# A change to a kernel

A Trainium2 kernel in raw Bass. Each change is traced through the code before it is run; then its result is given, and at the end why.

## The inputs

From the reference program:

~~~python
D_MODEL = 1024
BATCH = 1
SEQ = 256
DEPTH = 4
N_MIXERS = 3
Q_BLOCK = 128
RMS_EPS = 1e-6
SB_HEADS = 16
SB_HEAD_DIM = D_MODEL // SB_HEADS
S5_GROUP = 16
S5_GROUPS = D_MODEL // S5_GROUP
S5_STATE = 64
S5_DT_MIN = 1e-3
S5_DT_MAX = 1e-1
MLA_HEADS = 16
MLA_NOPE = 64
MLA_ROPE = 32
MLA_V = 64
MLA_Q_RANK = 384
MLA_KV_RANK = 256
ROPE_THETA = 10000.0
D_FF = 2816
N_EXPERTS = 8
TOP_K = 2
D_FF_EXPERT = 1408
N_SB = (DEPTH + 2) // 3
N_S5 = (DEPTH + 1) // 3
N_MLA = DEPTH // 3
N_DENSE = (DEPTH + 1) // 2
N_MOE = DEPTH // 2
kernel_name = 'hybrid_stickbreak_s5_mla_moe_trunk'
~~~

The reference program's inputs, by name, type and shape:

~~~text
x: float32 [1, 256, 1024]
norm_mix: float32 [4, 1024]
norm_ffn: float32 [4, 1024]
final_norm: float32 [1024]
sb_w_qkv: float32 [2, 1024, 3072]
sb_w_o: float32 [2, 1024, 1024]
s5_lambda_re: float32 [1, 64, 64]
s5_lambda_im: float32 [1, 64, 64]
s5_log_dt: float32 [1, 64]
s5_b_re: float32 [1, 64, 64, 16]
s5_b_im: float32 [1, 64, 64, 16]
s5_c_re: float32 [1, 64, 16, 64]
s5_c_im: float32 [1, 64, 16, 64]
s5_d: float32 [1, 1024]
s5_w_glu: float32 [1, 1024, 2048]
mla_w_in: float32 [1, 1024, 672]
mla_q_norm: float32 [1, 384]
mla_w_q_b: float32 [1, 384, 1536]
mla_kv_norm: float32 [1, 256]
mla_w_kv_b: float32 [1, 256, 2048]
mla_w_o: float32 [1, 1024, 1024]
ffn_w_gate_up: float32 [2, 1024, 5632]
ffn_w_down: float32 [2, 2816, 1024]
moe_w_router: float32 [2, 1024, 8]
moe_b_router: float32 [2, 8]
moe_w_gate_up: float32 [2, 8, 1024, 2816]
moe_w_down: float32 [2, 8, 1408, 1024]
~~~

## The kernel

This version passes the check below. Parts that the changes do not touch are left out, as marked.

~~~python
from contextlib import ExitStack
import numpy as np
import concourse.bass as bass
from concourse import mybir
F32 = mybir.dt.float32
F32R = mybir.dt.float32r
U32 = mybir.dt.uint32
I32 = mybir.dt.int32
ALU = mybir.AluOpType
ACT = mybir.ActivationFunctionType
AX = mybir.AxisListType
P = 128
D = 1024
L = 256
TT = L // P
KC = D // P
# ... lines 17 to 31 left out
C_ID, C_POW, C_TRI, C_ONE, C_CAUSAL, C_IOTA, C_LOWER, C_ONES, C_COS, C_SIN, C_SEL = (
# ... lines 33 to 75 left out
        both = (w + P) // 2
# ... lines 77 to 88 left out
def weight_pieces():
    pieces = []
    base = {}
# ... lines 92 to 102 left out
    def mark(name):
        base[name] = len(pieces)
# ... lines 105 to 119 left out
    mark("s5")
# ... lines 121 to 132 left out
    return pieces, base
# ... lines 134 to 139 left out
    for p0, (name, ix, r0, nr, c0, nc_) in enumerate(pieces):
# ... lines 141 to 143 left out
def hybrid_trunk(nc, consts, gain_cols, w_all, x_in, norm_mix, norm_ffn, final_norm, lam_re_in, lam_im_in,
                 log_dt_in, s5_bc, s5_skip, mla_q_norm, mla_kv_norm, w_router,
                 b_router, moe_w_gate_up, moe_w_down, out):
    pieces, base = weight_pieces()
    DCOLS = widths(D)
    GU_D, GU_E = widths(FF), widths(FE)
# ... lines 150 to 152 left out
    with ExitStack() as ctx:
# ... lines 154 to 159 left out
        PS = ctx.enter_context(nc.psum_tensor("PS", [P, 8, 512], F32))
# ... lines 161 to 170 left out
        stat = sb("stat", [P, 4, 4])
# ... lines 172 to 177 left out
        ident = cst[:, C_ID:C_ID + P]
# ... lines 179 to 206 left out
        s5m = stage(("hTf", [P, KC, L], F32), ("mm", [P, 2, 2, L], F32), ("vv_", [P, 2, L], F32), ("zz", [P, 2, L], F32),
# ... lines 208 to 211 left out
        s5g = s5m
# ... lines 213 to 249 left out
        gain_in = sem("gain_in")
# ... lines 251 to 254 left out
        nrm_sq, nrm_ms, nrm_rs, nrm_h = sem("nrm_sq"), sem("nrm_ms"), sem("nrm_rs"), sem("nrm_h")
        nrm_tp, nrm_hi, nrm_lo = sem("nrm_tp"), sem("nrm_hi"), sem("nrm_lo")
# ... lines 257 to 269 left out
        TAB0 = base["s5"] + RAW - 1
# ... lines 271 to 277 left out
        def load_piece(sp, p0, de=0):
            if TAB0 <= p0 < base["moe0"]:
# ... lines 280 to 286 left out
        def split_hi(act, p0, de=0):
            if p0 >= NP:
                return
            n = psize(p0)
            act.wait_ge(raw_in[p0 % RAW], 16 * (p0 // RAW + 1 + (KC // RAW if p0 >= TAB0 else 0))
                        + 16 * (MOE_PIECES // RAW) * de)
            if p0 >= SPL:
                act.wait_ge(w_used, p0 - SPL + 1 + MOE_PIECES * de)
            act.activation(whi[p0 % SPL][:, 0:n], raw[p0 % RAW][:, 0:n], ACT.Copy).then_inc(hi_done, 1)
        def split_lo(dve, p0, de=0):
            if p0 >= NP:
                return
            n = psize(p0)
            dve.wait_ge(hi_done, p0 + 1 + MOE_PIECES * de)
            dve.tensor_tensor(wlo[p0 % SPL][:, 0:n], raw[p0 % RAW][:, 0:n],
                              whi[p0 % SPL][:, 0:n].bitcast(F32), ALU.subtract).then_inc(lo_done, 1)
        FIRST = psize(0) // 2
        def split_first_hi(act):
            act.wait_ge(raw_in[0], 16)
            act.activation(whi[0][:, 0:FIRST], raw[0][:, 0:FIRST], ACT.Copy).then_inc(first_hi, 1)
            act.activation(whi[0][:, FIRST:2 * FIRST], raw[0][:, FIRST:2 * FIRST], ACT.Copy).then_inc(hi_done, 1)
# ... lines 308 to 314 left out
        def piece_ready(pe, p0, de=0):
# ... lines 316 to 322 left out
        def sp_program(sp):
# ... lines 324 to 327 left out
            for p0 in range(base["s5"] + RAW - 1):
# ... lines 329 to 331 left out
                if p0 == base["sb0"] + 8 + SPL + RAW:
                    s5_taps_load(sp, 0)
                    s5_powers_load(sp, 0)
                if p0 == base["sb0"] + 9 + SPL + RAW:
                    s5_taps_store(sp, 0)
                    s5_taps_load(sp, 1)
                    s5_powers_store(sp, 0)
                    s5_powers_load(sp, 1)
                for c in range(1, KC):
                    if p0 == base["dense0"] + ND["g", c] + SPL + RAW:
                        s5_powers_store(sp, c)
                        if c + 1 < KC:
                            s5_powers_load(sp, c + 1)
# ... lines 345 to 352 stand in the diff
            moe_loads(sp, 0)
            for p0 in range(base["mla"], base["moe1"]):
                load_piece(sp, p0)
            moe_loads(sp, 1)
            for t in range(TT):
                sp.wait_ge(nrm_h, TT * WHOLE[8] + t + 1)
                sp.dma_start(out[0].rearrange("(t p) d -> t p d", p=P)[t], h[:, t, :]).then_inc(out_s, 16)
            sp.wait_ge(out_s, 16 * TT)
        def moe_loads(sp, m):
            b = base[f"moe{m}"]
            with sp.Fori(0, NE) as e:
                for s in range(MOE_PIECES):
                    load_piece(sp, b + s, e)
        def x_ready(eng, n, t):
            if n == 0:
                eng.wait_ge(x_in_s[t], 16)
            else:
                eng.wait_ge(x_up, TT * (n - 1) + t + 1)
        STAGES = ["sb0", "dense0", "s5", "moe0", "mla", "dense1", "sb1", "moe1"]
        def held_back(n, count):
# ... lines 373 to 379 stand in the diff
        CHUNK_AT = {0: ((0, 0), (1, 0), (2, 0), (3, 0), (7, 0), (4, 0), (5, 0), (6, 0)),
                    1: AFTER_PROJ, 5: AFTER_PROJ,
                    4: ((4, 0), (5, 0), (6, 0), (7, 0), (2, 0), (3, 0), (4, 1), (5, 1)),
                    6: ((0, 0), (1, 0), (2, 0), (3, 0), (0, 1), (1, 1), (2, 1), (3, 1))}
# ... lines 384 to 389 stand in the diff
        def gain_of(n, k):
            return gain_t[:, n * KC + k:n * KC + k + 1]
        def turn_x(pe, n, ks):
            for k in ks:
                bank, half = CHUNK_AT[n][k]
                if half:
                    k0 = CHUNK_AT[n].index((bank, 0))
# ... lines 397 to 400 left out
                    else:
                        pe.wait_ge(nrm_hi, HI0[n] + k0 // 2 + 1)
                for t in range(TT):
                    i = pe.transpose(PS[:, bank, half * L + t * P:half * L + (t + 1) * P],
                                     x[:, t, k * P:(k + 1) * P], ident)
                i.then_inc(nrm_tp, 1)
        def rows_sq(act, n):
            for t in range(TT):
                x_ready(act, n, t)
                act.activation(h[:, t, :], x[:, t, :], ACT.Square, accum_out=stat[:, 0, t:t + 1])\
                    .then_inc(nrm_sq, 1)
        def sq_most(act, n, t):
            act.activation(JUNK[:, t, 0:MOST], x[:, t, 0:MOST], ACT.Square, accum_out=stat[:, 3, t:t + 1]).then_inc(nrm_sq, 1)
        def sq_last(act, n, t, c0=MOST):
            x_ready(act, n, t)
            act.activation(JUNK[:, t, c0:D], x[:, t, c0:D], ACT.Square, accum_out=stat[:, 0, t:t + 1]).then_inc(nrm_sq, 1)
        def xT_act(act, n, ks):
            for k in ks:
                act.wait_ge(nrm_tp, TP0[n] + k + 1)
                act.activation(xT[:, k, :], chunk(n, k), ACT.Copy).then_inc(nrm_hi, 1)
        def xT_dve(dve, n, ks):
            for k in ks:
                dve.wait_ge(nrm_tp, TP0[n] + k + 1)
                dve.tensor_copy(xT[:, k, :], chunk(n, k)).then_inc(nrm_lo, 1)
        def rows_hi(act, n, t):
            act.wait_ge(nrm_rs, TT * n + t + 1)
            act.activation(mo["hh"][:, t, :], x[:, t, :], ACT.Copy, scale=stat[:, 2, t:t + 1]).then_inc(m_hi, 1)
        def rows_lo(dve, n, t):
            dve.wait_ge(m_hi, TT * (n // 4) + t + 1)
            dve.scalar_tensor_tensor(out=mo["hl"][:, t, :], in0=x[:, t, :], scalar=stat[:, 2, t:t + 1],
                                     in1=mo["hh"][:, t, :].bitcast(F32), op0=ALU.mult, op1=ALU.subtract).then_inc(m_lo, 1)
        def norm_act(act, n):
            if n in ROUTED:
# ... lines 434 to 441 left out
                for p0 in held_back(n, 1 if n == 3 else 2):
                    split_hi(act, p0)
                return
            if n not in WHOLE:
                if n == 0:
                    act.wait_ge(cols_in, 16)
                for k in range(KC):
                    act.wait_ge(nrm_tp, TP0[n] + k + 1)
                    act.activation(hT_hi[:, k, :], chunk(n, k), ACT.Copy, scale=gain_of(n, k)).then_inc(nrm_hi, 1)
                if n == 0:
                    split_first_hi(act)
                if n == 6:
                    split_hi(act, base["sb1"] + 1)
                rows_sq(act, n)
# ... lines 456 to 472 stand in the diff
        def mean_most(dve, ts):
            CHAIN_V[0] += 1
            dve.tensor_scalar(stat[:, 1, ts], stat[:, 3, ts], 1.0 / D, EPS, ALU.mult, ALU.add).then_inc(chain_v, 1)
            dve.wait_ge(chain_v, CHAIN_V[0])
        def mean_last(dve, t):
            dve.scalar_tensor_tensor(out=stat[:, 1, t:t + 1], in0=stat[:, 0, t:t + 1], scalar=1.0 / D,
                                     in1=stat[:, 1, t:t + 1], op0=ALU.mult, op1=ALU.add).then_inc(nrm_ms, 1)
        def norm_dve(dve, n):
            if n in ROUTED:
                xT_dve(dve, n, (5, 7) if n == 3 else (7,))
                dve.wait_ge(nrm_sq, SQ0[n] + SQS[n])
                mean_last(dve, 1)
                return
            if n not in WHOLE:
                for k in range(KC):
                    dve.wait_ge(nrm_hi, HI0[n] + k + 1)
                    dve.scalar_tensor_tensor(out=hT_lo[:, k, :], in0=chunk(n, k), scalar=gain_of(n, k),
                                             in1=hT_hi[:, k, :].bitcast(F32), op0=ALU.mult, op1=ALU.subtract)\
                        .then_inc(nrm_lo, 1)
                if n == 0:
                    split_first_lo(dve)
                mean_sq(dve, n)
                if n in (0, 6):
                    for t in range(TT):
                        dve.wait_ge(nrm_rs, TT * n + t + 1)
                        dve.tensor_scalar(RS_DIAG[:, t, :], ident, stat[:, 2, t:t + 1], None, ALU.mult)\
# ... lines 499 to 504 stand in the diff
                dve.wait_ge(nrm_rs, TT * n + t + 1)
                if t == 0:
                    dve.wait_ge(gain_in, 16 * (WHOLE[n] + 1))
                dve.scalar_tensor_tensor(out=h[:, t, :], in0=x[:, t, :], scalar=stat[:, 2, t:t + 1],
                                         in1=gain[:], op0=ALU.mult, op1=ALU.mult).then_inc(nrm_h, 1)
            for p0 in held_back(n, 2):
                split_lo(dve, p0)
        def norm_pool(pool, n):
            if n == 0:
                pool.wait_ge(cst_in, 16)
            for t in range(TT):
                pool.wait_ge(nrm_ms, TT * n + t + 1)
                pool.tensor_tensor(stat[:, 2, t:t + 1], stat[:, 1, t:t + 1], cst[:, C_POW:C_POW + 1],
                                   ALU.pow).then_inc(nrm_rs, 1)
        def gain_after_sb(pool, a, n):
            pool.wait_ge(at_q, PAIRS * (a + 1))
            pool.wait_ge(at_k, PAIRS * (a + 1))
            pool.dma_start(gain[:], gain_src(n)).then_inc(gain_in, 16)
        def keep_warm(pe, bank, count):
            for _ in range(count):
                pe.matmul(PS[:, bank, :], ident, cst[:, C_IOTA:C_IOTA + 512], start=True, stop=True,
                          skip_group_check=True)
        WARM_BANK = (None, 7, 0, 4, 0, 7, 0, 7, None)
        def norm_pe(pe, n):
            if n == 0:
                pe.wait_ge(cst_in, 16)
                for t in range(TT):
                    pe.wait_ge(x_in_s[t], 16)
                    for k in range(KC):
                        bank = CHUNK_AT[0][k][0]
                        i = pe.transpose(PS[:, bank, t * P:(t + 1) * P], x[:, t, k * P:(k + 1) * P], ident)
                        if t == TT - 1:
                            i.then_inc(nrm_tp, 1)
                return
            if n == 4:
                keep_warm(pe, WARM_BANK[n], 1)
                for t in range(TT):
# ... lines 542 to 556 stand in the diff
            for t in range(TT):
                x_ready(pe, n, t)
            turn_x(pe, n, range(KC))
        def proj_pe(pe, b0, ready, n):
            for i, (c0, w) in enumerate(DCOLS):
                p = b0 + i
                piece_ready(pe, p)
                wp = wpiece(p, KC, w)
# ... lines 565 to 571 left out
        def proj_dve(dve, b0, between=None):
            for i, (c0, w) in enumerate(DCOLS):
# ... lines 574 to 578 left out
                if i < len(DCOLS) - 2:
                    split_lo(dve, b0 + i + SPL)
                    if between:
                        between()
# ... lines 583 to 598 left out
        def routed_proj_dve(dve, b0):
# ... lines 600 to 607 left out
            dve.tensor_scalar(stat[:, 1, 0:1], stat[:, 0, 0:1], 1.0 / D, EPS, ALU.mult, ALU.add).then_inc(nrm_ms, 1)
# ... lines 609 to 618 left out
        def routed_proj_act(act, b0):
            sq_last(act, 7, 0, 0)
            rows_hi(act, 7, 0)
            split_hi(act, b0 + SPL)
            act.wait_ge(x_most, 2)
            sq_most(act, 7, 1)
        def proj_act(act, b0):
            for i in range(len(DCOLS) - 1):
                split_hi(act, b0 + i + SPL)
# ... lines 628 to 674 left out
        def sb_pe(pe, a, n):
            b0 = base[f"sb{a}"]
# ... lines 677 to 753 left out
            for i in range(PAIRS + 2):
                if i < PAIRS:
                    scores(i)
                if i == 1:
                    keep_warm(pe, 7, 2)
# ... lines 759 to 767 left out
        def sb_act(act, a, n):
            b0 = base[f"sb{a}"]
            for i, (c0, w) in enumerate(DCOLS):
                split_hi(act, b0 + i + SPL)
            for i in range(3):
                split_hi(act, b0 + 3 + i + SPL)
            act.wait_ge(nrm_rs, TT * (n + 1))
            for i, (c0, w) in enumerate(DCOLS):
                act.wait_ge(w_used, b0 + 6 + i + 1)
                split_hi(act, b0 + 6 + i + SPL)
                act.activation(VV[:, 0, c0:c0 + w], PS[:, (2 * i) % 4, 0:w], ACT.Copy, scale=stat[:, 2, 0:1])\
# ... lines 779 to 782 left out
            for i in range(PAIRS + 2):
                if i < PAIRS:
# ... lines 785 to 788 left out
                    act.activation(z, z, ACT.Exp, scale=-1.0).then_inc(at_self, 1)
# ... lines 790 to 800 left out
                if i >= 2:
                    k = i - 2
                    act.wait_ge(at_pv, PAIRS * a + k + 1)
                    act.activation(hT_hi[:, k, :], PS[:, 6 + k % 2, 0:L], ACT.Copy).then_inc(at_oh, 1)
# ... lines 805 to 808 left out
        def sb_dve(dve, a, n):
            b0 = base[f"sb{a}"]
# ... lines 811 to 816 left out
            for i, (c0, w) in enumerate(DCOLS):
# ... lines 818 to 822 left out
                split_lo(dve, b0 + i + SPL)
            for i, (c0, w) in enumerate(DCOLS):
# ... lines 825 to 828 left out
                split_lo(dve, b0 + 3 + i + SPL)
            for i, (c0, w) in enumerate(DCOLS):
                dve.wait_ge(w_used, b0 + 6 + i + 1)
                dve.tensor_scalar(VV[:, 1, c0:c0 + w], PS[:, (2 * i + 1) % 4, 0:w], stat[:, 2, 1:2], None, ALU.mult)\
                    .then_inc(at_vd, 1)
                split_lo(dve, b0 + 6 + i + SPL)
# ... lines 835 to 851 left out
            if a == 0:
                s5_taps_dve(dve, 0)
# ... lines 854 to 856 left out
        def sb_pool(pool, a, n):
            def strict(t):
                for j in range(2):
                    v = t[:, j, :].rearrange("p (c q) -> p c q", q=P)[:, 0:3:2, :]
                    last = pool.affine_select(out=v, in_=v, compare_op=ALU.is_gt, fill=0.0, base=0,
# ... lines 862 to 872 left out
        JD = len(GU_D)
# ... lines 874 to 876 left out
        ND, NX = numbered(JD), numbered(len(GU_E))
        def turn_at(j):
            return (4 if j == 1 else 2) * 512
        def dense_pe(pe, f, n):
            b0 = base[f"dense{f}"]
# ... lines 882 to 897 left out
            def last_down(i, half):
                p, kc = b0 + ND["d", i], GU_D[i][1] // P
                if half == 0:
                    piece_ready(pe, p)
                    pe.wait_ge(f_lo, JD * f + i + 1)
                wp = wpiece(p, kc, D)
                for t in range(TT):
                    for c in range(kc):
                        s = slice(c * L + t * P, c * L + (t + 1) * P)
                        last = split3(pe, PS[:, 4 + 2 * t + half, :], (AHI[i % 2][:, s], ALO[i % 2][:, s]),
                                      at(wp, slice(None), c, slice(half * 512, half * 512 + 512)),
                                      False, i == JD - 1 and c == kc - 1)
                    if i == JD - 1 and (half, t) != (1, TT - 1):
# ... lines 911 to 913 left out
            for j in range(JD + 2):
                if j < JD:
                    if j >= 1:
                        pe.wait_ge(f_silu, JD * f + j)
                    gate_or_up("g", j)
                if j == JD:
                    last_down(JD - 2, 0)
                if 1 <= j <= JD:
                    pe.wait_ge(f_mul, JD * f + j)
                    for c in range(GU_D[j - 1][1] // P):
                        for t in range(TT):
                            o = turn_at(j) + c * L + t * P
                            last = pe.transpose(psf[:, o:o + P], ff["act"][:, t, c * P:(c + 1) * P], ident)
                    last.then_inc(f_tp, 1)
                if j == JD:
                    last_down(JD - 2, 1)
                elif j == JD + 1:
                    last_down(JD - 1, 0)
                    last_down(JD - 1, 1)
                elif 2 <= j:
# ... lines 934 to 936 left out
                    pe.wait_ge(f_lo, JD * f + i + 1)
# ... lines 938 to 946 left out
                if j < JD:
                    if j >= 2:
                        pe.wait_ge(f_lo, JD * f + j)
                    gate_or_up("u", j)
        def dense_act(act, f, n):
            b0 = base[f"dense{f}"]
            for j in range(JD + 2):
                if j < JD:
                    p, w = b0 + ND["g", j], GU_D[j][1]
                    act.wait_ge(w_used, p + 1)
                    if j >= 1:
                        act.wait_ge(f_mul, JD * f + j)
                    else:
                        act.wait_ge(nrm_rs, TT * (n + 1))
                    for t in range(TT):
                        i = act.activation(ff["sg"][:, t, 0:w], PS[:, t, 0:w], ACT.Silu, scale=stat[:, 2, t:t + 1])
                    i.then_inc(f_silu, 1)
                    split_hi(act, p + SPL)
                if 1 <= j <= JD:
                    m = GU_D[j - 1][1] // P * L
                    act.wait_ge(f_tp, JD * f + j)
                    act.activation(AHI[(j - 1) % 2][:, 0:m], psf[:, turn_at(j):turn_at(j) + m], ACT.Copy)\
                        .then_inc(f_hi, 1)
                if 2 <= j < JD:
                    split_hi(act, b0 + ND["d", j - 2] + SPL)
                if j < JD - 1:
                    split_hi(act, b0 + ND["u", j] + SPL)
                elif j == JD:
                    split_hi(act, b0 + ND["u", JD - 1] + SPL)
        def dense_dve(dve, f, n):
            b0 = base[f"dense{f}"]
            def low_part(j):
                m = GU_D[j][1] // P * L
                dve.wait_ge(f_hi, JD * f + j + 1)
                dve.tensor_tensor(ALO[j % 2][:, 0:m], psf[:, turn_at(j + 1):turn_at(j + 1) + m],
                                  AHI[j % 2][:, 0:m].bitcast(F32), ALU.subtract).then_inc(f_lo, 1)
            for j in range(JD):
                if f == 0 and j >= 2:
                    s5_taps_dve(dve, j - 1)
                if j >= 1:
                    low_part(j - 1)
                split_lo(dve, b0 + ND["g", j] + SPL)
                if f == 0 and j >= 1:
                    s5_powers_dve(dve, j)
                if j >= 2:
                    split_lo(dve, b0 + ND["d", j - 2] + SPL)
                p, w = b0 + ND["u", j], GU_D[j][1]
                dve.wait_ge(w_used, p + 1)
                dve.wait_ge(f_silu, JD * f + j + 1)
                for t in range(TT):
                    i = dve.scalar_tensor_tensor(out=ff["act"][:, t, 0:w], in0=PS[:, 2 + t, 0:w],
                                                 scalar=stat[:, 2, t:t + 1], in1=ff["sg"][:, t, 0:w],
                                                 op0=ALU.mult, op1=ALU.mult)
                i.then_inc(f_mul, 1)
                if j < JD - 1:
# ... lines 1002 to 1009 stand in the diff
                    if (half, t) == (1, TT - 1):
                        dve.wait_ge(w_used, b0 + 3 * JD)
                    else:
                        dve.wait_ge(f_down, 3 * f + 2 * half + t + 1)
                    i = dve.tensor_tensor(x[:, t, c], x[:, t, c], PS[:, 4 + 2 * t + half, :], ALU.add)
                    if half == 1:
                        i.then_inc(x_up, 1)
# ... lines 1017 to 1020 left out
        s5_gw, s5_ww, s5_cn = sem("s5_gw"), sem("s5_ww"), sem("s5_cn")
# ... lines 1022 to 1101 left out
        def s5_setup_act2(act):
# ... lines 1103 to 1108 left out
            act.activation(row(CO), row(ABS), ACT.Sin, scale=-1.0, bias=cst[0:ST, C_POW + 2:C_POW + 3]).then_inc(s5_a, 1)
        def s5_par_pe(pe):
            pe.wait_ge(s5_rows, 1)
            for q, src in enumerate((MAG, CO, SI, F_RE, F_IM)):
                last = pe.transpose(PS[:, 6, q * ST:(q + 1) * ST], row(src), ident[0:ST, 0:ST])
            last.then_inc(s5_parT, 1)
        def s5_par_act(act):
            act.wait_ge(s5_parT, 1)
            act.activation(s5_par[:].rearrange("p a t -> p (a t)"), PS[:, 6, 0:5 * ST], ACT.Copy)\
# ... lines 1118 to 1175 left out
        def s5_tables_pool(pool):
# ... lines 1177 to 1219 left out
            pool.memset(s5m["decay"][:, :, :, 0:1], 0.0)
            pool.memset(s5m["kb"][:], 0.0)
            glink(pool, pool.memset(s5m["xx"][:], 0.0))
            for c in range(2):
                s5_decay_pool(pool, c).then_inc(s5_dec, 1)
        def s5_decay_pool(pool, c):
            m = s5_par[:, 0, 4 * c:4 * c + 4].rearrange("p (t a) -> p t a", a=1).to_broadcast([P, 4, L // 4 - 1])
            return pool.tensor_copy(s5m["decay"][:, c % 2, :, 1:], m)
# ... lines 1228 to 1231 left out
        def s5_powers_dve(dve, c):
# ... lines 1233 to 1242 left out
            else:
                dve.wait_ge(s5_gw, 16 * c)
# ... lines 1245 to 1248 left out
            pr, pi = (pa[:, 4 * c:4 * c + 4, q, :].rearrange("p r (i a) -> p r i a", a=1).to_broadcast(shape)
                      for q in range(2))
            dve.tensor_copy(o[:, :, :, 0, :], cn_)
            dve.tensor_tensor(o[:, :, 0, 1:5, :], cr, pr, ALU.mult)
            link(dve.tensor_tensor(tmp, ci, pi, ALU.mult))
            dve.tensor_tensor(o[:, :, 1, 1:5, :], cr, pi, ALU.mult)
            link(dve.tensor_tensor(o[:, :, 0, 1:5, :], o[:, :, 0, 1:5, :], tmp, ALU.subtract))
# ... lines 1256 to 1262 stand in the diff
                ins.then_inc(chain_v, 1)
                dve.wait_ge(chain_v, k[0])
            o = ff["g_out"][:, T_W].rearrange("p (n q s) -> p n q s", n=4, q=2)
            tmp, af = ff["g_tmp"][:].rearrange("p (n s) -> p n s", n=4), ff["t_af"]
            bt = ff["t_bt"][:, 0:256].rearrange("p (q a s) -> p q a s", q=2, a=1)
            dve.wait_ge(s5_af, 80 * (c + 1))
            if c >= 1:
                dve.wait_ge(s5_ww, 16 * c)
                dve.wait_ge(s5_gp, c + 1)
# ... lines 1272 to 1279 stand in the diff
        def s5_pe(pe):
            hTf, xx, kb = s5m["hTf"], s5m["xx"], s5m["kb"]
# ... lines 1282 to 1290 stand in the diff
                    for j in range(4):
                        for r in range(4):
                            v = slice(32 * r, 32 * r + 32)
                            last = pe.matmul(PS[:, r, 64 * q:64 * q + 64], w[v, 3 - j, q, :], u[v, :, j],
                                             start=(j == 0), stop=(j == 3), skip_group_check=True)
                last.then_inc(s5_in, 1)
# ... lines 1297 to 1302 stand in the diff
                        last = pe.matmul(PS[32 * r:32 * r + 32, 6, 0:P], b[:, r, q, :],
                                         g[:, r, q, 0:4, :].rearrange("p i o -> p (i o)"), start=(q == 0), stop=(q == 1),
                                         skip_group_check=True)
                last.then_inc(s5_k, 1)
# ... lines 1307 to 1312 stand in the diff
                pe.matmul(o, s5m["dd"][:, c % 2, :], u, start=True, stop=False, skip_group_check=True)
                for d in range(4):
                    last = pe.matmul(by4(o)[:, :, d:4], kb[:, c % 2, d, :], by4(u)[:, :, 0:4 - d], start=False,
                                     stop=False, skip_group_check=True)
                last.then_inc(s5_cv, 1)
            def outputs(c):
                pe.wait_ge(s5_x, c + 1)
# ... lines 1320 to 1335 left out
            b0 = base["s5"]
# ... lines 1337 to 1356 left out
        def s5_act(act):
            act.wait_ge(s5_rd, 32)
            act.wait_ge(s5_dec, 2)
            act.wait_ge(s5_gw, 16 * KC)
            act.wait_ge(s5_ww, 16 * KC)
            for i in range(KC + 2):
                if i >= 2:
# ... lines 1364 to 1367 left out
                    act.activation(s5m["yt"][:, k % 2, :], PS[:, 5 + 2 * (k % 2), 0:L], ACT.Gelu_apprx_tanh)\
                        .then_inc(s5_ge, 1)
                    act.wait_ge(s5_ge, k + 1)
                    act.activation(hT_hi[:, k, :], s5m["yt"][:, k % 2, :], ACT.Copy).then_inc(s5_yh, 1)
                if i < KC:
                    if i >= 2:
                        act.wait_ge(s5_cv, i - 1)
                    act.activation(s5m["dd"][:, i % 2, :], ident, ACT.Copy, scale=dT[:, i:i + 1]).then_inc(s5_dd, 1)
                    act.wait_ge(s5_k, i + 1)
                    for r in range(4):
                        v = slice(32 * r, 32 * r + 32)
# ... lines 1379 to 1384 stand in the diff
                    act.wait_ge(x_most, 1)
                    for t in range(TT):
                        sq_most(act, 3, t)
                split_hi(act, b0 + 2 * i + SPL)
                if i >= 1:
                    act.wait_ge(s5_pr, i)
                if i == 2:
                    act.wait_ge(p_half, 1)
# ... lines 1393 to 1401 left out
                split_hi(act, b0 + 2 * i + 1 + SPL)
        def s5_dve(dve):
            vk = [CHAIN_V[0]]
            def mark(ins):
                vk[0] += 1
                ins.then_inc(chain_v, 1)
                return vk[0]
            def low(k):
                dve.wait_ge(s5_yh, k + 1)
                dve.tensor_tensor(hT_lo[:, k, :], s5m["yt"][:, k % 2, :], hT_hi[:, k, :].bitcast(F32), ALU.subtract)\
# ... lines 1412 to 1419 stand in the diff
                for q in range(2):
                    e = PS[:, 0:4, 64 * q:64 * q + 64].rearrange("p (a r) k -> p a r k", a=1).to_broadcast([P, 2, 4, 64])
                    last = dve.tensor_tensor(mm[:, q].rearrange("p a (r k) -> p a r k", r=4), e, rot, ALU.mult)
                last.then_inc(s5_m, 1)
                dve.wait_ge(s5_m, c + 1)
                n = mark(dve.tensor_tensor(vv[:, 0, :], mm[:, 0, 0, :], mm[:, 1, 1, :], ALU.subtract))
                n2 = mark(dve.tensor_tensor(vv[:, 1, :], mm[:, 0, 1, :], mm[:, 1, 0, :], ALU.add))
                d = decay[:, c % 2].rearrange("p t k -> p (t k)")
                dve.wait_ge(s5_dec, c + 1)
# ... lines 1429 to 1434 stand in the diff
                    n = mark(dve.tensor_tensor(pp[:, q], zq, tab_r(c), ALU.mult))
                if c >= 2:
                    dve.wait_ge(s5_o, c - 1)
                dve.wait_ge(chain_v, n)
                now, then = slice(1, 64), slice(0, 63)
# ... lines 1440 to 1445 stand in the diff
                low(k)
            def link(ins):
                dve.wait_ge(chain_v, mark(ins))
            b0 = base["s5"]
            for i, (c0, w) in enumerate(DCOLS):
                if i == 2:
                    break
                split_lo(dve, b0 + 2 * i + SPL)
# ... lines 1454 to 1465 left out
                split_lo(dve, b0 + 2 * i + 1 + SPL)
# ... lines 1467 to 1491 left out
            for r in range(4):
                src = afd[4 * c + r:4 * c + r + 1].rearrange("a q s -> a (q s)")
                sp.dma_start(ff["t_af"][32 * r:32 * r + 32].rearrange("p n q s -> p (n q s)"),
                             src.to_broadcast([32, 8 * P])).then_inc(s5_af, 16)
        def s5_powers_store(sp, c):
            sp.wait_ge(s5_gp, c + 1)
            sp.dma_start(tabs[c, :, T_G], ff["g_out"][:, T_G]).then_inc(s5_gw, 16)
# ... lines 1499 to 1506 stand in the diff
                if c < RAW:
                    sp.wait_ge(lo_done, base["s5"] + c)
                else:
                    sp.wait_ge(s5_o, c - RAW + 1)
                sp.dma_start(table(c)[:], tabs[c]).then_inc(raw_in[(TAB0 + c) % RAW], 16)
        m_ge, m_ovf = sem("m_ge"), sem("m_ovf")
        m_pe, m_dve = sem("m_pe"), sem("m_dve")
# ... lines 1514 to 1541 left out
        def moe_split(m, e, s):
            b = base[f"moe{m}"]
            return (b + MOE_PIECES * e + s, 0) if type(e) is int else (b + s, e)
        def moe_pe(pe, m, n):
# ... lines 1546 to 1551 left out
            for k in range(KC):
                if k % 2:
                    pe.wait_ge(nrm_lo, LO0[n] + k // 2 + 1)
                else:
                    pe.wait_ge(nrm_hi, HI0[n] + k // 2 + 1)
# ... lines 1557 to 1565 left out
            keep_warm(pe, 0, 2)
# ... lines 1567 to 1574 left out
            keep_warm(pe, 0, 1)
# ... lines 1576 to 1600 left out
            def expert(e, first, last_e, par):
# ... lines 1602 to 1614 left out
                def turn(j):
# ... lines 1616 to 1618 left out
                    for c in range(GU_E[j][1] // P):
                        last = pe.transpose(PS[:, 3, c * P:(c + 1) * P], mo["mact"][:, c * P:(c + 1) * P], ident)
                    last.then_inc(ex.tp, 1)
                def down(j, between=None):
# ... lines 1623 to 1632 left out
                    for half in range(2):
                        if half == 1 and between is not None:
                            turn(between)
# ... lines 1636 to 1645 left out
                if last_e:
                    pe.wait_ge(ex.yhi, g)
                    for t in range(TT):
                        last = pe.transpose(PS[:, 5, t * P:(t + 1) * P], mo["pick"][:, t, 1, :].bitcast(F32), ident)
# ... lines 1650 to 1671 left out
        def moe_act(act, m, n):
            act.wait_ge(m_dve, 3 * m + 2)
            act.activation(mo["gw"][:, :, 1:2], mo["gw"][:, :, 0:1], ACT.Exp).then_inc(m_ge, 1)
            def pair_hi(e, banks):
                for q, bank in enumerate(banks):
                    act.wait_ge(ex.gr, 2 * (NE * m + e) + q + 1)
                    for i in range(2):
                        act.activation(hT_hi[:, 2 * q + i, :], PS[:, bank, i * L:(i + 1) * L], ACT.Copy,
                                       scale=gain_of(n, 2 * q + i)).then_inc(ex.ghi, 1)
            def expert(e, first, last_e, par):
                g = NE * m + e
                def sp_(kind, j):
                    p, de = moe_split(m, e, NX[kind, j])
                    split_hi(act, p + SPL, de)
# ... lines 1686 to 1688 left out
                for j in range(JE + 1):
# ... lines 1690 to 1696 left out
                    if j == 0:
                        sp_("u", 0)
                        if last_e:
                            act.wait_ge(ex.pt, 2 * m + 1)
                            act.activation(mo["put"][:].rearrange("p t s -> p (t s)"), PS[:, 5, 0:L], ACT.Copy)\
# ... lines 1702 to 1705 left out
                    act.activation(MHI[(j - 1) % 2][:, 0:wm], PS[:, 3, 0:wm], ACT.Copy).then_inc(ex.ahi, 1)
# ... lines 1707 to 1714 left out
                if last_e:
                    act.wait_ge(ex.pt, 2 * m + 2)
                    act.activation(mo["yhi"][:, 0:512], PS[:, 4, :], ACT.Copy).then_inc(ex.put, 1)
                used("d", JE - 1)
                if last_e:
                    act.activation(mo["yhi"][:, 512:1024], PS[:, 5, :], ACT.Copy).then_inc(ex.yhi, 1)
                else:
                    if not first:
                        act.wait_ge(ex.stored, 16 * ((NE - 1) * m + e))
                    act.activation(mo["ysb"][:], psf[:, 2048:3072], ACT.Copy).then_inc(ex.yhi, 1)
# ... lines 1725 to 1734 left out
        def moe_dve(dve, m, n):
# ... lines 1736 to 1746 left out
            dve.wait_ge(nrm_rs, TT * (n + 1))
            dve.wait_ge(m_wr, 32 * (m + 1))
            dve.wait_ge(m_pe, 3 * m + 2)
            for t in range(TT):
                i = dve.scalar_tensor_tensor(out=lg[:, t, :], in0=PS[:, 2, t * NE:(t + 1) * NE], scalar=stat[:, 2, t:t + 1],
# ... lines 1752 to 1832 left out
            def pair_lo(e, banks):
                g = NE * m + e
                for q, bank in enumerate(banks):
                    dve.wait_ge(ex.ghi, 4 * g + 2 * q + 2)
                    for k in (2 * q, 2 * q + 1):
                        dve.scalar_tensor_tensor(out=hT_lo[:, k, :], in0=PS[:, bank, (k % 2) * L:(k % 2 + 1) * L],
                                                 scalar=gain_of(n, k), in1=hT_hi[:, k, :].bitcast(F32),
                                                 op0=ALU.mult, op1=ALU.subtract).then_inc(ex.glo, 1)
            def expert(e, first, last_e, par):
                g = NE * m + e
                def sp_(kind, j):
                    p, de = moe_split(m, e, NX[kind, j])
                    split_lo(dve, p + SPL, de)
# ... lines 1846 to 1889 left out
            held = list(held_back(n, 2 if n == 3 else 3))
            split_lo(dve, held[0])
            pair_lo(0, FIRST_BANKS)
            for p0 in held[1:]:
                split_lo(dve, p0)
# ... lines 1895 to 1902 left out
                expert(2 * pair + 1, False, False, 1)
            expert(NE - 2, False, False, 0)
            expert(NE - 1, False, True, 1)
            xadd()
            CHAIN_V[0] = mk[0]
            dve.wait_ge(ex.xa, 4 * (m + 1))
            rest_dve(dve, m)
            for t in range(TT):
# ... lines 1911 to 1917 stand in the diff
                pool.wait_ge(m_dve, 3)
            pool.dma_start(wr[:, :, 0:NE], w_router[m].rearrange("(k p) e -> p k e", p=P)).then_inc(m_wr, 16)
            pool.dma_start(rb, b_router[m].rearrange("(a e) -> a e", a=1).to_broadcast([P, NE])).then_inc(m_wr, 16)
        def router_weigh(pool, m, n):
            pool.wait_ge(cols_in, 16)
            pool.wait_ge(m_wr, 32 * (m + 1))
            g = gain_t[:, n * KC:(n + 1) * KC].rearrange("p (k a) -> p k a", a=1).to_broadcast([P, KC, NE])
            pool.tensor_tensor(wr[:, :, 0:NE], wr[:, :, 0:NE], g, ALU.mult).then_inc(m_wg, 1)
# ... lines 1926 to 1954 left out
        def rest_pe(pe, m):
            r = rest[m]
            with pe.If(tokens_left(pe, m)):
                pe.wait_ge(ex.xa, 4 * (m + 1))
                with pe.Fori(0, NE) as e:
# ... lines 1960 to 1967 left out
                    for t in range(TT):
                        last = pe.transpose(PS[:, 5, t * P:(t + 1) * P], ov["opick"][:, t, :], ident)
# ... lines 1970 to 2067 left out
        def mla_pe(pe):
            b0 = base["mla"]
# ... lines 2070 to 2080 left out
            keep_warm(pe, 6, 4)
            pe.wait_ge(l_cn, 1)
            for t in range(TT):
                for c in range(CN // P):
                    o = 2048 + c * L + t * P
                    pe.transpose(psf[:, o:o + P], cn[:, t, c * P:(c + 1) * P], ident)
                last = pe.transpose(PS[0:QH, 7, t * P:(t + 1) * P], cn[:, t, CN + ROPE - QH:CN + ROPE], ident)
            last.then_inc(l_tp, 1)
            keep_warm(pe, 0, 5)
            pe.wait_ge(l_lo, 1)
            for i in range(2):
# ... lines 2092 to 2132 left out
                for j in range(HG):
                    for t in range(TT):
                        last = pe.transpose(PS[0:QH, 4 + j // 2, (j % 2) * L + t * P:(j % 2) * L + (t + 1) * P],
                                            qt[:, t, j * QH:(j + 1) * QH], ident)
                    if j % 2:
                        last.then_inc(l_qt, 1)
            def scores(i):
                if i == 0:
                    keep_warm(pe, 2, 3)
# ... lines 2142 to 2150 left out
                pe.matmul(s[:, 0:P], ident, causal, start=False, stop=True, skip_group_check=True)
                pe.matmul(s[:, L:L + P], ident, causal, start=False, stop=True, skip_group_check=True)\
                    .then_inc(l_s, 1)
            def turn(i):
# ... lines 2155 to 2157 left out
                for c in range(3):
                    last = pe.transpose(PS[:, 4 + i % 2, c * P:(c + 1) * P], ml[f"pb{i % 4}"][:, c * P:(c + 1) * P], ident)
# ... lines 2160 to 2170 left out
            def turn_out(g):
# ... lines 2172 to 2174 left out
                for c in range(2):
                    for t in range(TT):
                        last = pe.transpose(PS[:, 3, c * L + t * P:c * L + (t + 1) * P],
                                            ml["ot"][:, g % 2, t, c * P:(c + 1) * P], ident)
# ... lines 2179 to 2190 left out
        def mla_act(act):
            b0 = base["mla"]
            act.wait_ge(nrm_sq, SQ0[5])
            for q, w in enumerate((QR, KVR)):
# ... lines 2195 to 2198 left out
                split_hi(act, b0 + q + SPL)
            act.wait_ge(l_tp, 1)
            for k0, k1 in ((0, 2), (2, 4), (4, 5)):
                act.activation(hT_hi[:, k0:k1, :].rearrange("p k l -> p (k l)"), psf[:, 2048 + k0 * L:2048 + k1 * L], ACT.Copy)\
                    .then_inc(l_hi, 1)
            kr = PS[NOPE:QH, 7, 0:L].rearrange("p (a l) -> p a l", a=1).to_broadcast([ROPE, HG, L])
            act.activation(kTm[NOPE:QH, 0:HG, :], kr, ACT.Copy).then_inc(l_kr, 1)
            for i in range(2):
# ... lines 2207 to 2209 left out
                act.activation(qt[:, 0, :].rearrange("p (a n) -> p a n", a=2), PS[:, 0:2, 0:384], ACT.Copy)\
                    .then_inc(l_qa, 1)
                split_hi(act, b0 + 2 + 2 * i + SPL)
                act.wait_ge(l_kn, i + 1)
                for j in range(0, 4, 2):
                    act.activation(kTm[0:NOPE, HG * i + 2 * j:HG * i + 2 * j + 2, :],
                                   PS[0:NOPE, 4 + j, :].rearrange("p (a l) -> p a l", a=2), ACT.Copy).then_inc(l_ke, 1)
                act.wait_ge(w_used, b0 + 4 + 2 * i)
                act.activation(vm[:, 0, 512 * i:512 * i + 512], PS[:, 0, :], ACT.Copy).then_inc(l_va, 1)
                split_hi(act, b0 + 3 + 2 * i + SPL)
                for j in range(0, 4, 2):
                    act.wait_ge(l_qt, 4 * i + j + 1)
                    act.activation(qTm[:, HG * i + 2 * j:HG * i + 2 * j + 2, :],
                                   PS[0:QH, 4 + j, :].rearrange("p (a l) -> p a l", a=2), ACT.Copy).then_inc(l_qe, 1)
            for i in range(HEADS + 5):
                if i < HEADS:
# ... lines 2226 to 2229 left out
                    for t, (c, w) in enumerate(((0, P), (P, L))):
                        ins = act.activation(pb[:, c:c + w], PS[:, i % 3, c:c + w], ACT.Exp,
                                             bias=ml["nm"][:, i % 4, t:t + 1], scale=MLA_SCALE,
# ... lines 2233 to 2237 left out
        def out_hi(act, g):
            act.wait_ge(l_ot, g + 1)
            act.activation(hT_hi[:, 2 * g:2 * g + 2, :].rearrange("p k l -> p (k l)"), PS[:, 3, :], ACT.Copy)\
                .then_inc(l_oh, 1)
        def mla_dve(dve):
            b0 = base["mla"]
# ... lines 2244 to 2249 left out
            dve.wait_ge(nrm_rs, TT * 5)
            dve.tensor_scalar(stat[:, 3, 0:2], stat[:, 1, 0:2], EPS, None, ALU.mult)
            cos_rs, sin_rs = (rt[:, o:o + 32].rearrange("p (t f) -> p t f", t=TT) for o in (128, 160))
            for t in range(TT):
                dve.tensor_scalar(cos_rs[:, t, :], cosv[:, t, :], stat[:, 2, t:t + 1], None, ALU.mult)
                i = dve.tensor_scalar(sin_rs[:, t, :], sinv[:, t, :], stat[:, 2, t:t + 1], None, ALU.mult)
            link(i)
            for q, w in enumerate((QR, KVR)):
                dve.wait_ge(l_sq, 2 * q + 2)
                dve.scalar_tensor_tensor(out=st[:, 4 + 2 * q:6 + 2 * q], in0=st[:, 2 * q:2 * q + 2], scalar=1.0 / w,
                                         in1=stat[:, 3, 0:2], op0=ALU.mult, op1=ALU.add).then_inc(l_ms, 1)
# ... lines 2261 to 2275 left out
            split_lo(dve, b0 + SPL)
            split_lo(dve, b0 + 1 + SPL)
# ... lines 2278 to 2290 left out
            for i in range(2):
# ... lines 2292 to 2302 left out
                split_lo(dve, b0 + 2 + 2 * i + SPL)
# ... lines 2304 to 2309 left out
                split_lo(dve, b0 + 3 + 2 * i + SPL)
# ... lines 2311 to 2357 left out
        def _(act):
            norm_act(act, 0)
            for p0 in range(1, SPL):
                split_hi(act, p0)
# ... lines 2362 to 2380 left out
        def _(dve):
            norm_dve(dve, 0)
            for p0 in range(1, SPL):
                split_lo(dve, p0)
# ... lines 2385 to 2462 left out
~~~

## The check

Each version is built for the chip and then run in the instruction-level simulator with its race detector on. The run must end, and the outputs must be finite and agree with the reference within bounds. A version can fail by a data race, a semaphore race, a deadlock, NaN or inf, wrong values, a read of memory that it has not written, or a refusal by the build. The simulator fills memory that was never written with NaN and refuses most reads of bytes that still belong to an earlier tile. The race detector takes semaphore waits and drains, with what follows from them, as order. Queue order serves between TensorE's matmuls and transposes, except in the row-tile case below; on another engine it does not order a compute instruction's write after an earlier compute instruction's read, whatever the distance. It also counts as data races, when nothing orders them, two engines on one PSUM bank and 32-partition quadrant, reads included; two matmuls from different row tiles of one tiling mode into one bank and quadrant; and two Pool instructions in which different Q7 cores both read or both write the same 16 partitions, the cores being counted from each operand's start partition. A wait on an engine's compute instruction covers its earlier compute instructions. Most reads of SBUF or PSUM bytes last written under another tensor's name are refused, padding included.

## Change 1, to the kernel above

~~~diff
--- before.py
+++ after.py
@@ -345,8 +345,9 @@
                     if p0 == base["dense0"] + ND["u", c] + SPL + RAW:
                         s5_taps_store(sp, c)
                         s5_taps_load(sp, c + 1)
+            s5_loads(sp, range(2))
             s5_taps_store(sp, KC - 1)
-            s5_loads(sp)
+            s5_loads(sp, range(2, KC))
             for p0 in range(base["s5"] + RAW - 1, base["moe0"]):
                 load_piece(sp, p0)
             sp.wait_ge(s5_o, KC)
@@ -373,7 +374,7 @@
             return range(base[STAGES[n]] + SPL - count, base[STAGES[n]] + SPL) if 1 <= n < 8 else ()
         WHOLE = {2: 0, 8: 1}
         ROUTED = (3, 7)
-        TURNS, HIS, LOS, SQS = ([8, 8, 4, 8, 8, 8, 8, 8], [8, 8, 4, 4, 8, 8, 8, 4], [8, 8, 0, 4, 8, 8, 8, 4],
+        TURNS, HIS, LOS, SQS = ([8, 8, 4, 8, 8, 8, 8, 8], [8, 8, 8, 4, 8, 8, 8, 4], [8, 8, 0, 4, 8, 8, 8, 4],
                                 [2, 2, 2, 4, 2, 2, 2, 3, 2])
         TP0, HI0, LO0, SQ0 = ([sum(c[:n]) for n in range(9)] for c in (TURNS, HIS, LOS, SQS))
         AFTER_PROJ = ((6, 0), (7, 0), (2, 0), (3, 0), (4, 0), (5, 0), (6, 1), (7, 1))
@@ -384,6 +385,7 @@
         CHUNK_AT.update({3: ((4, 0), (5, 0), (6, 0), (7, 0), (4, 1), (5, 1), (6, 1), (7, 1)),
                          7: ((6, 0), (7, 0), (4, 0), (1, 0), (0, 0), (2, 0), (3, 0), (5, 0))})
         JUNK, MOST = mo["yg"], 6 * P
+        S5_TURNS = (6, 5, 7, 4)
         def chunk(n, k):
             bank, half = CHUNK_AT[n][k]
             return PS[:, bank, half * L:half * L + L]
@@ -456,17 +458,20 @@
                 for p0 in held_back(n, 1):
                     split_hi(act, p0)
                 return
+            if n == 2:
+                split_hi(act, base["s5"] + 1)
             rows_sq(act, n)
-            for p0 in held_back(n, 2):
-                split_hi(act, p0)
             if n == 8:
                 return
-            for j in range(4):
-                act.wait_ge(nrm_tp, TP0[n] + j + 1)
-                act.activation(s5m["hTf"][:, 2 * j:2 * j + 2, :].rearrange("p k l -> p (k l)"), PS[:, j, :],
-                               ACT.Copy).then_inc(nrm_hi, 1)
-        def mean_sq(dve, n):
             for t in range(TT):
+                act.wait_ge(nrm_rs, TT * n + t + 1)
+                act.activation(h[:, t, :], x[:, t, :], ACT.Copy, scale=stat[:, 2, t:t + 1]).then_inc(nrm_h, 1)
+            for k in range(KC):
+                act.wait_ge(nrm_tp, TP0[n] + k // 2 + 1)
+                act.activation(s5m["hTf"][:, k, :], PS[:, S5_TURNS[k // 2], (k % 2) * L:(k % 2 + 1) * L], ACT.Copy,
+                               scale=gain_of(n, k)).then_inc(nrm_hi, 1)
+        def mean_sq(dve, n, ts=range(TT)):
+            for t in ts:
                 dve.wait_ge(nrm_sq, SQ0[n] + t + 1)
                 dve.tensor_scalar(stat[:, 1, t:t + 1], stat[:, 0, t:t + 1], 1.0 / D, EPS, ALU.mult, ALU.add)\
                     .then_inc(nrm_ms, 1)
@@ -499,6 +504,10 @@
                             .then_inc(rs_diag, 1)
                 for p0 in held_back(n, 2):
                     split_lo(dve, p0)
+                return
+            if n == 2:
+                s5_taps_dve(dve, JD - 1, lambda t: mean_sq(dve, n, (t,)))
+                split_lo(dve, base["s5"] + 1)
                 return
             mean_sq(dve, n)
             for t in range(TT):
@@ -542,15 +551,14 @@
                     x_ready(pe, n, t)
                 turn_x(pe, n, range(KC))
                 return
-            keep_warm(pe, WARM_BANK[n], 4)
+            keep_warm(pe, WARM_BANK[n], 3)
             for t in range(TT):
                 pe.wait_ge(nrm_h, TT * WHOLE[n] + t + 1)
                 for k in range(KC):
                     o = (k % 2) * L + t * P
-                    i = pe.transpose(PS[:, k // 2, o:o + P], h[:, t, k * P:(k + 1) * P], ident)
+                    i = pe.transpose(PS[:, S5_TURNS[k // 2], o:o + P], h[:, t, k * P:(k + 1) * P], ident)
                     if t == TT - 1 and k % 2:
                         i.then_inc(nrm_tp, 1)
-            keep_warm(pe, 7, 2)
         def hT_ready(pe, n, k=KC - 1):
             pe.wait_ge(nrm_lo, LO0[n] + k + 1)
         def late_turns(pe, n):
@@ -1002,8 +1010,6 @@
                     split_lo(dve, p + SPL)
             low_part(JD - 1)
             split_lo(dve, b0 + ND["u", JD - 1] + SPL)
-            if f == 0:
-                s5_taps_dve(dve, JD - 1)
             for half in range(2):
                 c = slice(half * 512, half * 512 + 512)
                 for t in range(TT):
@@ -1256,7 +1262,7 @@
             link(dve.tensor_tensor(tmp, ci, pr, ALU.mult))
             dve.tensor_tensor(o[:, :, 1, 1:5, :], o[:, :, 1, 1:5, :], tmp, ALU.add).then_inc(s5_gp, 1)
             CHAIN_V[0] = k[0]
-        def s5_taps_dve(dve, c):
+        def s5_taps_dve(dve, c, between=None):
             k = [CHAIN_V[0]]
             def link(ins):
                 k[0] += 1
@@ -1272,8 +1278,12 @@
             b0, b1 = (bt[:, q].to_broadcast([P, 4, P]) for q in range(2))
             dve.tensor_tensor(o[:, :, 0], af[:, :, 0], b0, ALU.mult)
             link(dve.tensor_tensor(tmp, af[:, :, 1], b1, ALU.mult))
+            if between:
+                between(0)
             dve.tensor_tensor(o[:, :, 1], af[:, :, 1], b0, ALU.mult)
             link(dve.tensor_tensor(o[:, :, 0], o[:, :, 0], tmp, ALU.add))
+            if between:
+                between(1)
             link(dve.tensor_tensor(tmp, af[:, :, 0], b1, ALU.mult))
             CHAIN_V[0] = k[0]
             dve.tensor_tensor(o[:, :, 1], o[:, :, 1], tmp, ALU.subtract).then_inc(s5_gd, 1)
@@ -1282,9 +1292,8 @@
             by4 = lambda a: a.rearrange("p (k i) -> p k i", i=4)
             def inputs(c):
                 table_in(pe, c)
-                if c == 0:
-                    pe.wait_ge(nrm_hi, HI0[2] + 4)
-                else:
+                pe.wait_ge(nrm_hi, HI0[2] + c + 1)
+                if c:
                     pe.wait_ge(s5_m, c)
                 w, u = tab_w(c), by4(hTf[:, c, :])
                 for q in range(2):
@@ -1297,6 +1306,8 @@
             def kernels(c):
                 if c >= 1:
                     pe.wait_ge(s5_ke, c)
+                else:
+                    pe.wait_ge(nrm_hi, HI0[2] + 2)
                 g, b = tab_g(c), tab_b(c)
                 for q in range(2):
                     for r in range(4):
@@ -1307,6 +1318,8 @@
             def within(c):
                 pe.wait_ge(s5_ke, c + 1)
                 pe.wait_ge(s5_dd, c + 1)
+                if c < 2:
+                    pe.wait_ge(nrm_hi, HI0[2] + 4 + 2 * c)
                 if c >= 2:
                     pe.wait_ge(s5_ge, c - 1)
                 o, u = PS[:, 5 + 2 * (c % 2), 0:L], hTf[:, c, :]
@@ -1379,6 +1392,8 @@
                         last = act.activation(s5m["kb"][v, i % 2, :, v], PS[v, 6, 0:P].rearrange("p (d o) -> p d o", d=4),
                                               ACT.Copy)
                     last.then_inc(s5_ke, 1)
+                    if i == 0:
+                        split_hi(act, base["s5"] + 2)
             b0 = base["s5"]
             for i, (c0, w) in enumerate(DCOLS):
                 if i == 2:
@@ -1412,8 +1427,6 @@
                     .then_inc(s5_yl, 1)
             mm, vv, zz, pp, xx, decay = (s5m[k] for k in ("mm", "vv_", "zz", "pp", "xx", "decay"))
             k3 = lambda a: a.rearrange("p (r k) -> p r k", r=4)
-            dve.wait_ge(s5_gw, 16 * KC)
-            dve.wait_ge(s5_ww, 16 * KC)
             for c in range(KC):
                 rot = tab_r(c).rearrange("p a (r k) -> p a r k", r=4)
                 dve.wait_ge(s5_in, c + 1)
@@ -1429,6 +1442,9 @@
                 for q, ready in enumerate((n, n2)):
                     dve.wait_ge(chain_v, ready)
                     z = mark(dve.tensor_tensor_scan(zz[:, q, :], d, vv[:, q, :], 0.0, ALU.mult, ALU.add))
+                if c == 0:
+                    dve.wait_ge(s5_gw, 16 * KC)
+                    dve.wait_ge(s5_ww, 16 * KC)
                 for q in range(2):
                     dve.wait_ge(chain_v, z - 1 + q)
                     zq = zz[:, q, :].rearrange("p (a l) -> p a l", a=1).to_broadcast([P, 2, L])
@@ -1440,6 +1456,8 @@
                 dve.tensor_tensor(xx[:, c % 2, 0, :, now], k3(pp[:, 0, 0, :])[:, :, then], k3(pp[:, 1, 1, :])[:, :, then], ALU.add)
                 dve.tensor_tensor(xx[:, c % 2, 1, :, now], k3(pp[:, 1, 0, :])[:, :, then], k3(pp[:, 0, 1, :])[:, :, then],
                                   ALU.subtract).then_inc(s5_x, 1)
+                if c == 0:
+                    split_lo(dve, base["s5"] + 2)
                 if c >= 3:
                     low(c - 3)
             for k in range(KC - 3, KC):
@@ -1499,8 +1517,8 @@
         def s5_taps_store(sp, c):
             sp.wait_ge(s5_gd, c + 1)
             sp.dma_start(tabs[c, :, T_W], ff["g_out"][:, T_W]).then_inc(s5_ww, 16)
-        def s5_loads(sp):
-            for c in range(KC):
+        def s5_loads(sp, cs):
+            for c in cs:
                 sp.wait_ge(s5_tw[c % 2], 16 * (c // 2 + 1))
                 sp.wait_ge(s5_gw, 16 * (c + 1))
                 sp.wait_ge(s5_ww, 16 * (c + 1))
@@ -1911,7 +1929,7 @@
                 dve.sem_inc(x_up, 1)
         def router_load(pool, m):
             if m == 0:
-                pool.wait_ge(nrm_h, TT)
+                pool.wait_ge(gain_in, 16)
                 glink(pool, pool.memset(wr, 0.0))
             else:
                 pool.wait_ge(m_pe, 3)
~~~

### Trace

1. Hunks in order.
- SP issues table loads 0 and 1 before `s5_taps_store(sp, KC - 1)`.
- HIS[2] goes from 4 to 8, and `S5_TURNS = (6, 5, 7, 4)` is new.
- `norm_act` for n=2: splits piece s5+1, writes `h` on ACT, evacuates eight chunks with gain (`nrm_h`, `nrm_hi`).
- `norm_dve` for n=2: taps 7 with the means interleaved, then split s5+1.
- `norm_pe`: banks 6, 5, 7, 4; less warm-up.
- `dense_dve` loses taps 7; `s5_taps_dve` gains `between`.
- `s5_pe`: new `nrm_hi` waits. `s5_act` and `s5_dve`: split of s5+2. `s5_dve`: the `s5_gw`/`s5_ww` waits move.
- `s5_loads(sp, cs)`; `router_load` waits `gain_in` instead of `nrm_h`.

2. Counts. ACT at n=2 gives one `nrm_hi` per k, eight, matching HIS[2]=8; later stages index through HI0, which is summed from that list. `nrm_tp` rises at t=1 on odd k, four times, matching TURNS[2]=4. The evacuation waits `TP0[n] + k // 2 + 1`: k=0,1 need 1; k=4 needs 3; k=7 needs 4. `nrm_h` gets two increments from ACT at n=2 and two from DVE at n=8, where SP waits 3 and 4. The second writer starts long after PE has waited for 1 and 2. Counts agree.

3. Split order. The n=6 code splits sb1+1 and then `held_back(n, 1)`, so SPL is 3 and the old held pieces were s5+1 and s5+2. Dense piece order is g0 u0 g1 u1 g2 d0 u2 … g7 d5 u7 d6 d7 (JD=8): u7 is index 21, and 21+3=24 is s5. So s5 is split in `dense_*`, s5+1 in the norm, s5+2 in S5 trip 0, and s5+3 by the later `split_hi(act, b0 + 2 * i + SPL)`. Every piece is split once, in order, by both engines.

4. Does the SP order deadlock? Loads 0 and 1 wait `lo_done` at s5 and s5+1; the second is met by `split_lo(dve, b0 + ND["u", JD - 1] + SPL)`, which precedes taps 7. They need `s5_ww` 16 and 32, from stores 0 and 1. Taps 7 needs `s5_ww` 112, from store 6, issued inside the piece loop. None depends on store 7. Load 2 waits `lo_done` s5+2, met in `norm_dve`. If RAW is 4, load 3 waits s5+3, given after DVE trip c=0. That trip needs `s5_in` 1, `s5_gw` and `s5_ww` 128, all from operations earlier on SP than load 3. ACT reaches split s5+2 after `s5_k` 1 from `kernels(0)`, which needs table 0 only. The chain has no cycle.

5. Can one store fill the count of another in `s5_ww >= 16`? Taps c waits `s5_ww` at 16c before rewriting `g_out`, and the store of c follows `s5_gd`. Stores are thus serial, and the same holds for `s5_gw` through `dve.wait_ge(s5_gw, 16 * c)`.

6. PSUM banks of the new transposes. Dense results sit in banks 4+2t+half, so t=0 transposes into 6 and 7 touch the results of t=1. PE waits `nrm_h` 1. ACT emits that after `rows_sq`, whose t=1 part waits `x_up` 4, the last DVE add (half 1, t=1). All four banks are read by then. `keep_warm` uses bank 0, whose last Silu read is behind `f_silu`, DVE and `f_mul`.

7. PSUM banks after the transposes. `inputs(c)` writes banks 0-3, last read as dense banks before `f_lo` JD. `kernels(0)` writes bank 6 and waits HI0+2, which covers chunks 0 and 1. `within(0)` writes bank 5 with HI0+4 (chunks 2, 3); `within(1)` writes bank 7 with HI0+6 (chunks 4, 5). `inputs(7)` has waited HI0+8 before anything later could meet bank 4. `inputs(c)` reads `hTf[:, c, :]` behind HI0+c+1. No unguarded bank shows; what `outputs` writes is left out.

8. ACT rewriting `h`. Square writes `h[:, t, :]` and increments `nrm_sq`; DVE's mean waits it, Pool's pow follows, and ACT waits `nrm_rs` before the Copy. The write pair is ordered. `stat[:, 2, t]` is written before `nrm_rs`. The gain moves to a per-partition scale after the transpose, algebraically equal; ACT waited `cols_in` at n=0. `gain_of(2, k)` reads columns 16-23 of a table already used at n=3 and n=7. Whether the host fills those columns is left out.

9. `s5_taps_dve` with `between`. Each call follows a `link`, and the means increment only `nrm_ms`, so the `chain_v` numbering holds. DVE runs means 0 and 1 after the x adds, as ACT's squares need; no mutual wait arises. The o[:,:,1] product is covered by the later linked operations before the subtract.

10. Staging overlap. After `between(1)` the last product and subtract still use `g_tmp`, `t_af`, `t_bt` and `g_out`, while ACT may reach `hTf`. DVE also writes `mm`, `vv_`, `zz` before the moved `s5_ww` wait. Is any of those bytes shared? `s5_in` 1 does not imply `s5_gd` 8, and queue order on DVE does not order a write after an earlier read. Safety therefore needs `hTf` disjoint from the taps buffers, `mm` from `g_tmp` and `g_out`, and `vv_`, `zz`, which follow DVE's wait for `s5_m`, from `g_out`, which the stores may still read. The offsets of both stages are left out. In the passing version `hTf` was already written with no `s5_ww` wait, so it clears `g_out`; the printed lines do not settle the rest. The wait is kept before `pp`, and ACT keeps its waits before `dd`, `kb` and `yt`. No collision can be shown.

11. `router_load` at m=0. The old `nrm_h` wait ended DVE's reads of `gain` at n=2. That reader is gone: the scale now comes from `gain_t`. Only the DMA into `gain` remains, and `gain_in` 16 covers its landing. If `wr` shares bytes with anything else there, the definition is left out. At n=8 DVE still waits `gain_in` 32.

12. New operands: ACT Copy with a [P,1] scale from SBUF, reading PSUM or SBUF and writing fp32 SBUF, is a form the Trainium skill allows, with pointer scale operands. The sizes do not grow.

13. Weighing: counts, banks, split order and SP order all close, in part on left-out lines. The riskiest access is the write of `mm`/`hTf` near the taps buffers, which rests on an unseen layout; the retained `s5_ww` wait before `pp` closes the printed part. Second is the `wr` memset, closed by `gain_in` for the gain bytes. If it fails, a data race there would come first. The forecast is a pass.

Verdict before the run: it passes the check (chance of passing: 66 in 100).

### Result

The version passed the check. It also gave the right result on a Trainium2 chip.

## Why change 1 passed

A near version failed with a data race:

~~~text
PsumBankConflict: PSUM bank conflict (core 0): PE WRITE(PS) and the earlier Activation READ(PS) both use PSUM bank 0, partitions 0-31, and nothing orders them: the earlier instruction is Activation instruction #138 and engine PE is only synchronized with Activation instructions through #137.
Prior Instruction I-913 : ACT Activation wait:S[nrm_tp]>=17 out=[dt.float32@hTf_set+256:[[2048, 128], [1, 256]]] in=[dt.float32@PS_set+256:[[4096, 128], [1, 256]], 0, dt.float32@gain_t_set+17:[[64, 128], [1, 1]], 0] func=ActivationFunctionType.Copy  update:S[nrm_hi]++1
[cut]
~~~

From that version to this one:

~~~diff
--- before.py
+++ after.py
@@ -386,4 +386,5 @@
                          7: ((6, 0), (7, 0), (4, 0), (1, 0), (0, 0), (2, 0), (3, 0), (5, 0))})
         JUNK, MOST = mo["yg"], 6 * P
+        S5_TURNS = (6, 5, 7, 4)
         def chunk(n, k):
             bank, half = CHUNK_AT[n][k]
@@ -468,5 +469,5 @@
             for k in range(KC):
                 act.wait_ge(nrm_tp, TP0[n] + k // 2 + 1)
-                act.activation(s5m["hTf"][:, k, :], PS[:, k // 2, (k % 2) * L:(k % 2 + 1) * L], ACT.Copy,
+                act.activation(s5m["hTf"][:, k, :], PS[:, S5_TURNS[k // 2], (k % 2) * L:(k % 2 + 1) * L], ACT.Copy,
                                scale=gain_of(n, k)).then_inc(nrm_hi, 1)
         def mean_sq(dve, n, ts=range(TT)):
@@ -556,5 +557,5 @@
                 for k in range(KC):
                     o = (k % 2) * L + t * P
-                    i = pe.transpose(PS[:, k // 2, o:o + P], h[:, t, k * P:(k + 1) * P], ident)
+                    i = pe.transpose(PS[:, S5_TURNS[k // 2], o:o + P], h[:, t, k * P:(k + 1) * P], ident)
                     if t == TT - 1 and k % 2:
                         i.then_inc(nrm_tp, 1)
@@ -1306,4 +1307,6 @@
                 if c >= 1:
                     pe.wait_ge(s5_ke, c)
+                else:
+                    pe.wait_ge(nrm_hi, HI0[2] + 2)
                 g, b = tab_g(c), tab_b(c)
                 for q in range(2):
@@ -1316,4 +1319,6 @@
                 pe.wait_ge(s5_ke, c + 1)
                 pe.wait_ge(s5_dd, c + 1)
+                if c < 2:
+                    pe.wait_ge(nrm_hi, HI0[2] + 4 + 2 * c)
                 if c >= 2:
                     pe.wait_ge(s5_ge, c - 1)
~~~

The easiest place to break is `inputs(0)`, which now starts after one evacuated chunk: `pe.wait_ge(nrm_hi, HI0[2] + c + 1)`. Its matmuls write `PS[:, r, 64 * q:64 * q + 64]`, banks 0-3, while ACT still has seven chunks to read out of PSUM.

In the near version the turned chunks lay in `PS[:, k // 2, ...]`, also banks 0-3. The message names the ACT read: `gain_t_set+17` is 2*8+1, so k=1, at PS offset 256 in bank 0. PE was synchronized through #137, likely chunk 0, while chunk 1 is #138. The PE instruction is cut off; it is likely the first matmul of `inputs(0)`.

`S5_TURNS = (6, 5, 7, 4)` moves the chunks to banks that `inputs` does not write. The two new `nrm_hi` waits, in `kernels` and `within`, guard the later reuse. `kernels(0)` writes bank 6 after HI0+2, when chunks 0 and 1 are out. `within(0)` writes bank 5 after HI0+4, and `within(1)` writes bank 7 after HI0+6.

The deciding rule is that two engines on one bank and quadrant need an order. It stands in the message and in the check, and the Trainium skill's PSUM page says the same of the chip, even for disjoint columns. The near version on a chip: not run.

The trace in hindsight. The forecast was right. Step 7 decided it: it matched banks 6, 5 and 7 to the counts HI0+2, +4 and +6.

Step 4 is false in "all from operations earlier on SP": `s5_in` is incremented by PE, in `last.then_inc(s5_in, 1)`. Only table load 0, which it needs, is earlier on SP. The same step is false in that `kernels(0)` "needs table 0 only": it also waits `nrm_hi` at HI0+2, which ACT gives earlier, in its norm. The deadlock conclusion stands.

Step 3 rested on the left-out piece numbering, step 4 on a guessed RAW, step 7 for bank 4 on the left-out `outputs`, step 8 on the unseen gain table, step 10 on the unseen staging offsets, and step 11 on a guess about what the old `nrm_h` wait protected and on the left-out `wr`. The pass shows no fault reported at these places.

Step 13 ranked the staging overlap as riskiest; the near run failed on the PSUM banks instead.

To carry over. When a consumer's wait is cut from all evacuated chunks to the first one, list the PSUM banks of the chunks still unread and check that each bank the consumer writes is either not among them or behind a wait on that bank's last read.
